# A change to a kernel

A Trainium2 kernel in raw Bass. Each change is traced through the code before it is run; then its result is given, and at the end why.

## The inputs

From the reference program:

~~~python
D_MODEL = 1024
BATCH = 1
SEQ = 1024
DEPTH = 2
CTX_LEN = 256
GRID_W = 64
D_BRANCH = D_MODEL // 2
N_EVEN = (DEPTH + 1) // 2
N_ODD = DEPTH // 2
POOL_WINDOWS = (2, 4, 8, 16)
POOL_GROUP = D_BRANCH // len(POOL_WINDOWS)
SHORT_CONV_W = 3
RWKV_HEAD = 64
RWKV_HEADS = D_BRANCH // RWKV_HEAD
D_DECAY_LORA = 32
D_AAA_LORA = 32
D_GATE_LORA = 96
CONF_CONV_W = 31
EVEN_IN = 6 * D_BRANCH
ODD_IN = 8 * D_BRANCH
NORM_EPS = 1e-6
LNX_EPS = 64e-5
CONF_LN_EPS = 1e-5
_first_inputs = first_inputs
_narrow_inputs = first_inputs
DEPTH_2 = 1
N_ATT_HEADS = 8
ATT_HEAD_DIM = 64
ATT_WIDTH = N_ATT_HEADS * ATT_HEAD_DIM
KV_LATENT = 128
IDX_HEADS = 4
IDX_DIM = 64
TOPK_MAX = 256
Q_BLOCK = 128
N_MLP_GROUPS = 8
MLP_GROUP_DIM = 64
MLP_WIDTH = N_MLP_GROUPS * MLP_GROUP_DIM
CHUNK = 128
MIX_WIDTH = ATT_WIDTH + MLP_WIDTH
D_FF = 2816
DEEPNORM_ALPHA = float((2 * DEPTH_2) ** 0.25)
DEEPNORM_BETA = float((8 * DEPTH_2) ** -0.25)
LN_EPS = 1e-5
_first_inputs_2 = second_inputs
def setup_inputs(seed=0):
    out = dict(first_inputs(seed))
    for name, value in second_inputs(seed + 1).items():
        if name != "x":
            out[name + "_2"] = value
    return out
def setup_inputs(seed=0):
    import zlib
    import numpy as np
    out = dict(_drawn_inputs(seed))
    spreads = {}
    factors = {'kv_norm_g_2': 2.745}
    for name, (base, spread) in spreads.items():
        noise = np.random.default_rng([zlib.crc32(name.encode()), seed]).standard_normal(out[name].shape)
        drawn = base * np.exp(spread * noise) if base else spread * noise
        out[name] = __import__('jax').numpy.asarray(drawn.astype(out[name].dtype))
    for name, factor in factors.items():
        out[name] = (out[name] * factor).astype(out[name].dtype)
    return out
~~~

## The kernel

This version passes the check below. Parts that the changes do not touch are left out, as marked.

~~~python
from contextlib import ExitStack, contextmanager
import itertools
import concourse.bass as bass
import numpy as np
from concourse import mybir
P = 128
D = 1024
KD = D // P
SEQ = 1024
CTX = 256
T = SEQ + CTX
DB = 512
JB = DB // P
LINE = 64
PAD_T = SEQ + 2 + CTX
# ... lines 16 to 22 left out
MAIN_CHUNKS = [(0, 512), (512, 512)]
# ... lines 24 to 27 left out
HALF = 64
# ... lines 29 to 42 left out
        self.base = 0
# ... lines 44 to 63 left out
def program(nc, A):
# ... lines 65 to 80 left out
    with root:
        def sb(ctx, name, shape):
            return ctx.enter_context(nc.sbuf_tensor(name, shape, fp32))
        def sem(name):
            return Sem(nc, root, name)
        def two_views(ctx, name, shape, dtypes=(fp32, fp32r)):
            at = -(-nc.sbuf_base // 32) * 32
            first = ctx.enter_context(nc.sbuf_tensor(name, shape, dtypes[0]))
            return first, nc.alloc_sbuf_tensor_at(name + "_again", shape, dtypes[1], offset=at)
        PS = root.enter_context(nc.psum_tensor("PS", [P, 8 * 512], fp32))
        def bank(b, n=512, at=0):
            return PS[:, b * 512 + at:b * 512 + at + n]
# ... lines 93 to 100 left out
        def v(name, j=0, n=1):
            return vec[:, VCOL[name] + j:VCOL[name] + j + n]
        dve_step, act_step, pool_step = sem("dve_step"), sem("act_step"), sem("pool_step")
# ... lines 104 to 113 left out
        landed = [sem(f"landed{s}") for s in range(4)]
        slot_in = [sem(f"slot_in{s}") for s in range(2)]
# ... lines 116 to 123 left out
            def _(pool):
                for q in credited:
                    pool.sem_inc(q.h, 1)
                    q.base += 1
                for e, i in EPS.items():
                    nc.gpsimd.memset(epsc[:, i:i + 1], e).then_inc(pool_step.h, 1)
                nc.gpsimd.memset(avg[:, :], 1.0 / D).then_inc(pool_step.h, 1)
        pool_step.base += 5
        STAT_BANKS = (6, 7, 2)
        squared, summed, totalled = sem("squared"), sem("summed"), sem("totalled")
# ... lines 134 to 183 left out
        sq_done, sum_done, std_done, norm_done, mean_done, cen_done = [
            sem(n) for n in ("sq_done", "sum_done", "std_done", "norm_done", "mean_done", "cen_done")]
        def eps_col(e):
            return epsc[:, EPS[e]:EPS[e] + 1]
        class Parts:
            def __init__(self, ctx, name, kt, width):
                self.high = ctx.enter_context(nc.sbuf_tensor(f"{name}_high", [P, kt, width], fp32r))
                self.low = ctx.enter_context(nc.sbuf_tensor(f"{name}_low", [P, kt, width], fp32r))
        def high_part(out, x):
            return nc.scalar.activation(out, x, ACT.Copy)
        def low_part(out, x, high):
            return nc.vector.tensor_tensor(out, x, high.bitcast(fp32), ALU.subtract)
        class Weights:
            def __init__(self, ctx, name, kt):
                self.raw, self.raw_rest = two_views(ctx, f"{name}_raw", [P, 2, kt, P])
                self.high = ctx.enter_context(nc.sbuf_tensor(f"{name}_wh", [P, 2, kt, P], fp32r))
# ... lines 200 to 236 left out
        rstd_ready, scaled, var_summed = sem("rstd_ready"), sem("scaled"), sem("var_summed")
# ... lines 238 to 495 left out
                    def _(sp):
                        for i, (gi, m) in enumerate(items):
                            if i >= 2 or not primed:
                                ring.load(sp, i // 2, i % 2, w_dram[m])
                            if i == 1:
                                head.on_sp(sp)
                        load_following(ring, sp, n_items, following)
                    @block.scalar
                    def _(act):
                        def finish(i):
                            gi, m = items[i]
                            if squares:
                                act.wait_ge(evacuated[i % 2].h, evacuated[i % 2].base + i // 2 + 1)
                                totals.square(act, gi, m)
                        steps = in_turn(n_items, lambda i: ring.cut_high(act, i // 2, i % 2), finish, primed, following)
                        head.lead_act(act)
                        next(steps)
                        head.on_act(act, [0])
                        for i, _ in enumerate(steps):
                            if i == 1:
                                head.on_act(act, range(1, len(chunks)))
                            norm.early_act(act, i, totalled.base)
# ... lines 518 to 572 left out
        def deepnorm_update(m, t, w, at, alpha=ALPHA):
            x = xT[:, m, t:t + w]
            return nc.vector.scalar_tensor_tensor(x, x, alpha, PS[:, at:at + w], ALU.mult, ALU.add)
        def in_e_stage(ring, parts, head, following):
# ... lines 577 to 579 left out
            PW = (SEQ // LINE) * LW + CTX + 16
# ... lines 581 to 639 left out
                    def _(pool):
                        nc.gpsimd.memset(pad[:, :], 0.0).then_inc(pool_step.h, 1)
# ... lines 642 to 822 left out
        conv_done, conf_done, y_ready = sem("conv_done"), sem("conf_done"), sem("y_ready")
        def mix_stage(u_first):
# ... lines 825 to 830 left out
            with ExitStack() as ctx:
# ... lines 832 to 846 left out
                heads_in = sb(ctx, "heads_in", [P, JB, COPIES])
                heads_out = sb(ctx, "heads_out", [COPIES, JB, P])
# ... lines 849 to 879 left out
                M = {n: sem("mx_" + n).h for n in names}
# ... lines 881 to 1153 left out
        def scan_stage():
            NC = P // HALF
# ... lines 1156 to 1168 left out
            with ExitStack() as ctx:
                tin = sb(ctx, "scan_tin", [P, 12, JB, P])
                AR = sb(ctx, "AR", [P, 2, 2, JB, NC, 2, HALF])
# ... lines 1172 to 1215 left out
                with nc.Block("scan") as block:
# ... lines 1217 to 1253 left out
                    def _(dve):
                        link = Link(dve, dve_step)
                        r, k_, vv, kk, ld, aa = range(6)
                        def decays(g, p, ds):
                            if g == 0:
                                dve.wait_ge(reset_in.h, reset_in.base + 16)
                                dve.wait_ge(pool_step.h, pool_step.base + 1)
# ... lines 1261 to 1290 left out
                        def operands(g, p):
                            if g:
                                dve.wait_ge(scan_in_sem.h, g * LOADS + scan_in_sem.base)
                            else:
                                dve.wait_ge(pool_step.h, pool_step.base + 4)
# ... lines 1296 to 1328 left out
                        def body(g, p, out):
# ... lines 1330 to 1340 left out
                            def pairs_turned(c, b):
                                src = PS[:, b * 512:(b + 2) * 512].rearrange("p (u t) -> p u t", t=HALF)
# ... lines 1343 to 1408 left out
                    def _(act):
# ... lines 1410 to 1425 left out
                        def identities():
                            act.wait_ge(loaded.h, loaded.base + 16)
                            act.wait_ge(pool_step.h, pool_step.base + 2)
# ... lines 1429 to 1439 left out
                        def body(g, p, out):
                            last = g == LAST
                            exps = [iter(()) if last else exponentials(g + 1, 1 - p, d) for d in range(2)]
                            def move(dst, src, done, n, ready):
                                act.wait_ge(S[done], n)
                                nc.scalar.activation(dst, src, ACT.Copy).then_inc(S[ready], 1)
# ... lines 1446 to 1494 left out
                    def _(pool):
                        def join_values(g):
                            if g:
                                pool.wait_ge(scan_in_sem.h, g * LOADS + scan_in_sem.base)
                            else:
                                pool.wait_ge(rkv_in.h, rkv_in.base + 32)
                            for d in range(2):
                                for c in range(NC):
                                    nc.gpsimd.tensor_copy(Vc[:, :, c, d], tin[:, 6 * d + 2, :, tokens(c, d)])\
                                        .then_inc(S["v_ready"], 1)
                        for n, x in enumerate((plog[:, :, :, :, :, :], LMB[:, :, :, :], LMK[:, :, :, :], ST[:, :, :, :])):
                            nc.gpsimd.memset(x, 0.0).then_inc(pool_step.h, 1)
                        join_values(0)
                        def body(g, p, out):
                            if g != LAST:
                                join_values(g + 1)
                        all_turns(body)
                    @block.tensor
                    def _(pe):
                        def turn_over(g, p, lo, hi):
# ... lines 1515 to 1518 left out
                            for n in range(lo, hi):
# ... lines 1520 to 1522 left out
                                for j in range(JB):
                                    src = (Vc[:, j], AR[:, p, 0, j], Bc[:, j], Kc[:, j])[m][:, c]
# ... lines 1525 to 1528 left out
                        def body(g, p, out):
# ... lines 1530 to 1545 left out
                            def spread(place, src, lhsT, rhs_, done):
                                for j, h, d in units:
                                    u, at = unit_at(j, h), halves[src(h, d)]
                                    b, n, to = place(h, d)
                                    ins = nc.tensor.matmul(bank(b, HALF, (n + j) * HALF)[halves[to]], lhsT[at, u],
                                                           rhs_[at, u], start=True, stop=True)
                                    if j == JB - 1:
                                        ins.then_inc(S[done], 1)
# ... lines 1554 to 1606 left out
                            def across(b, lhsT, rhs_, done, inc, start=True, stop=True, begin=False, at=0):
                                for j, h, d in units:
                                    hp = halves[h]
                                    ins = nc.tensor.matmul(bank(b + d, HALF, at + j * HALF)[hp], lhsT(j, h, d), rhs_(j, h, d),
                                                           start=start if not begin else j == 0, stop=stop,
                                                           skip_group_check=True)
                                    if inc and j == JB - 1:
                                        ins.then_inc(S[done], 1)
                            for c in range(NC):
                                end = last_turn and c == NC - 1
# ... lines 1617 to 1630 left out
                                if out is not None:
# ... lines 1632 to 1635 left out
                                    for j, h, d in units:
                                        hp = halves[h]
                                        ins = nc.tensor.matmul(bank(o_bank + d, HALF, c * 256 + j * HALF)[hp], ST[hp, d, j],
                                                               AR[hp, p, 1, j, c, d], start=j == 0,
                                                               stop=False, skip_group_check=True)
# ... lines 1641 to 1647 left out
                                if not end:
# ... lines 1649 to 1652 left out
                                if not end:
# ... lines 1654 to 1669 left out
                q.base += 16 * (LAST + 1)
            akk_in.base += 64
            rkv_in.base += 32
            slot_in[0].base += LOADS * LAST
            pool_step.base += 4
            stored[0].base += 32 * MAIN_TURNS
            o_ready.base += 4 * MAIN_TURNS
# ... lines 1677 to 1695 stand in the diff
                    def _(sp):
                        for j in range(JB):
                            for n in (OF, OB):
# ... lines 1699 to 1710 stand in the diff
                        def centred(j):
                            pe.wait_ge(rows_added.h, rows_added.base + j + 2)
                            if j >= 2:
                                pe.wait_ge(rows_kept.h, rows_kept.base + 2 * j - 2)
                            for c, (t, w) in enumerate(MAIN_CHUNKS):
                                last = nc.tensor.matmul(bank(2 * (j % 2) + c), centre[:, :], tin[:, j, OF, t:t + w], start=True,
                                                        stop=True)
# ... lines 1718 to 1743 stand in the diff
                        for j in range(JB):
                            dve.wait_ge(row_in[j].h, row_in[j].base + 32)
                            nc.vector.tensor_tensor(tin[:, j, OF], tin[:, j, OF], tin[:, j, OB], ALU.add)\
# ... lines 1747 to 1765 stand in the diff
                        for j in range(JB):
                            act.wait_ge(rows_centred.h, rows_centred.base + j + 1)
                            rows = PS[:, j % 2 * 1024:j % 2 * 1024 + SEQ]
                            if j >= 2:
                                act.wait_ge(heads_summed.h, heads_summed.base + j - 1)
                            nc.scalar.activation(sq[:, j % 2], rows, ACT.Square).then_inc(rows_kept.h, 1)
                            nc.scalar.activation(o[:, j], rows, ACT.Copy, scale=v("lnx_g", j)).then_inc(rows_kept.h, 1)
# ... lines 1773 to 1795 stand in the diff
            tiles += [(at + j, "shift", j) for at in (4, 8, 12) for j in range(JB)]
            tiles += [(j, "plain", j) for j in range(JB)]
            return tiles + [(ZC_AT + j, "silu", j) for j in range(JB)] + [(ZD_AT + j, "out", j) for j in range(JB)]
        def in_o_stage(ring, parts, head, u_first):
            HALF_TAPS = 15
            TAPS = 2 * HALF_TAPS + 1
            TAPS_A_TILE = 6
            tiles = in_o_order()
# ... lines 1804 to 1809 left out
            def chunks_of(m):
                return ALL_CHUNKS if tiles[m][0] < 12 else MAIN_CHUNKS
# ... lines 1812 to 1817 left out
            with ExitStack() as ctx:
# ... lines 1819 to 1824 left out
                def psum(m):
                    return PS[:, m % 2 * 1536:m % 2 * 1536 + span(m)]
                with nc.Block("in_o") as block:
                    @block.sync
                    def _(sp):
                        for m in range(2, n_tiles):
                            ring.load(sp, m // 2, m % 2, A["in_o"][tiles[m][0]])
                        for m, (tile, kind, j) in enumerate(tiles):
                            if kind == "plain" and j < U_AHEAD:
                                sp.wait_ge(stored[m % 2].h, stored[m % 2].base + 16 * (stores_ahead(m) + 1))
                                sp.dma_start(u_first[:, j], u_pad[j]).then_inc(landed[j].h, 16)
                    @block.gpsimd
                    def _(pool):
                        nc.gpsimd.memset(zpad[:, :, 0:1], 0.0)
                        nc.gpsimd.memset(zpad[:, :, SEQ + 1:SEQ + 3], 0.0)
                        nc.gpsimd.memset(zpad[:, :, PAD_T + 1:PAD_T + 2], 0.0).then_inc(pool_step.h, 1)
# ... lines 1841 to 1875 left out
                    def _(act):
                        def finish(m):
# ... lines 1878 to 1889 left out
                            if m == 2 * JB:
                                act.wait_ge(evacuated[1].h, evacuated[1].base + JB)
                                act.wait_ge(pool_step.h, pool_step.base + 1)
# ... lines 1893 to 1900 left out
                            if kind == "out":
                                act.wait_ge(y_ready.h, y_ready.base + j + 1)
# ... lines 1903 to 1905 left out
                            if kind == "shift":
                                mu = SHIFTED[tile // JB][1]
                                nc.scalar.activation(zmix[:, s], zpad[:, s, 1:PAD_T + 1], ACT.Copy,
                                                     scale=mu_rest[:, mu * 4 + j:mu * 4 + j + 1]).then_inc(rested.h, 1)
# ... lines 1910 to 1921 left out
                        for m, _ in enumerate(steps):
                            if m == MEAN_AFTER:
                                for c, (t, w) in enumerate(MAIN_CHUNKS):
                                    for j in range(JB):
                                        act.wait_ge(cen_done.h, cen_done.base + c * JB + j + 1)
                                        nc.scalar.activation(h[:, j, t:t + w], cv[:, j, t:t + w], ACT.Square)\
                                            .then_inc(sq_done.h, 1)
                            if m == VAR_AFTER:
                                for c in range(2):
                                    act.wait_ge(sum_done.h, sum_done.base + c + 1)
                                    nc.scalar.activation(cstd[:, c], bank(VAR_BANKS[c]), ACT.Sqrt, scale=float(D) / DB,
                                                         bias=eps_col(1e-5)).then_inc(std_done.h, 1)
# ... lines 1934 to 1943 left out
                    def _(dve):
# ... lines 1945 to 1972 left out
                        def finish(m):
# ... lines 1974 to 1983 left out
                            elif kind == "out":
# ... lines 1985 to 1988 left out
                                nc.vector.tensor_tensor(x, x, cv[:, j, :], ALU.mult).then_inc(y_ready.h, 1)
# ... lines 1990 to 1994 left out
                        for m, _ in enumerate(steps):
# ... lines 1996 to 2001 left out
                            if m == MEAN_AFTER:
                                assert taken == TAPS * JB
                                dve.wait_ge(conv_done.h, conv_done.base + TAPS * JB)
                                for c, (t, w) in enumerate(MAIN_CHUNKS):
                                    dve.wait_ge(mean_done.h, mean_done.base + c + 1)
                                    for j in range(JB):
                                        x = cv[:, j, t:t + w]
                                        nc.vector.scalar_tensor_tensor(x, bank(MEAN_BANKS[c]), -float(D) / DB, x,
                                                                       ALU.mult, ALU.add).then_inc(cen_done.h, 1)
                            if m == VAR_AFTER:
                                for c, (t, w) in enumerate(MAIN_CHUNKS):
                                    dve.wait_ge(std_done.h, std_done.base + c + 1)
                                    nc.vector.reciprocal(cstd[:, c], cstd[:, c]).then_inc(rstd_ready.h, 1)
                                    dve.wait_ge(rstd_ready.h, rstd_ready.base + 3 + c + 1)
                                    dve.wait_ge(cen_done.h, cen_done.base + JB * (c + 1))
# ... lines 2017 to 2038 left out
        def ffn_stage(name, ring, w_up, w_down, head, norm, is_last, following):
# ... lines 2040 to 2084 left out
            with ExitStack() as ctx:
                xh = ctx.enter_context(nc.sbuf_tensor(f"{name}_x_high", [P, 7, KH, 512], fp32r))
# ... lines 2087 to 2156 left out
                with nc.Block(name) as block:
# ... lines 2158 to 2193 left out
                    def _(pool):
                        def sums(q):
                            done = sums_done.base + 4 * (q - N_PLAIN)
                            pool.wait_ge(raw_in[q % 2].h, raw_in[q % 2].base + 64 * ((q - N_PLAIN) // 2 + 1))
                            a11, a12, a21, a22 = (slot(q, w) for w in ("A11", "A12", "S3", "A22"))
                            s1, s2, s4 = (slot(q, w) for w in ("S1", "S2", "S4"))
                            await_slot(pool, q, "S1")
                            nc.gpsimd.tensor_tensor(s1, a21, a22, ALU.add).then_inc(sums_done.h, 1)
                            await_slot(pool, q, "S2")
                            pool.wait_ge(sums_done.h, done + 1)
                            nc.gpsimd.tensor_tensor(s2, s1, a11, ALU.subtract).then_inc(sums_done.h, 1)
                            nc.gpsimd.tensor_tensor(a21, a11, a21, ALU.subtract).then_inc(sums_done.h, 1)
                            await_slot(pool, q, "S4")
                            pool.wait_ge(sums_done.h, done + 2)
                            nc.gpsimd.tensor_tensor(s4, a12, s2, ALU.subtract).then_inc(sums_done.h, 1)
                        sums(2)
                        for q in range(3, KF):
                            sums(q)
# ... lines 2212 to 2304 left out
                    def _(act):
                        def x_part(o, i, n):
                            high, bias = row(xh, o, i), row_bias(o, i)
# ... lines 2308 to 2606 left out
        def mixer_stage(mT, ring, head, following):
            NQ, NH = SEQ // P, 8
# ... lines 2609 to 2634 left out
            with ExitStack() as mixer:
# ... lines 2636 to 2685 left out
                with ExitStack() as ctx:
# ... lines 2687 to 2707 left out
                        return {"gate": mT[:, tile % 8 % 4 + 4, :], "value": vz[:, tile % 4, :], "latent": cT[:, :],
                                "query": mT[:, tile % 4, :]}[kind]
                    with nc.Block("in_2") as block:
                        @block.sync
                        def _(sp):
                            sp.dma_start(tri, A["tri"]).then_inc(S["mx_loaded"], 16)
                            sp.dma_start(neg, A["neg"]).then_inc(S["mx_loaded"], 16)
                            for half in range(2):
                                sp.dma_start(bsb[64 * half:64 * half + 64], A["gmlp_bs"][half].to_broadcast([64, 4, P]))\
                                    .then_inc(S["mx_loaded"], 16)
                            for m in range(n_tiles):
                                if m >= 2:
                                    ring.load(sp, m // 2, m % 2, A["w_in"][tiles[m][1]])
                                if m == 2:
                                    sp.wait_ge(evacuated[0].h, evacuated[0].base + 1)
                                    sp.dma_start(mT[64:P, 3, :], mT[0:64, 2, :]).then_inc(S["ki_doubled"], 16)
                                    sp.dma_start(scratch(4, 4), A["gmlp_ws"].rearrange("p (k g) t -> p k (g t)", g=2))\
                                        .then_inc(S["mx_loaded"], 16)
                            sp.wait_ge(w_low[0].h, w_low[0].base + n_tiles // 2)
                            sp.dma_start(uk, A["w_uk"].rearrange("p h d -> p (h d)")).then_inc(S["a_weights"], 16)
                            sp.dma_start(uv, A["w_uv"].rearrange("p h d -> p (h d)")).then_inc(S["a_weights"], 16)
                        @block.gpsimd
                        def _(pool):
                            head.on_pool(pool)
# ... lines 2732 to 2819 left out
                        def _(act):
# ... lines 2821 to 2854 left out
                            for m, _ in enumerate(steps):
# ... lines 2856 to 2874 left out
                                if m == KV_AFTER:
                                    for c in range(2):
                                        act.wait_ge(S["c_summed"], c + 1)
                                        nc.scalar.activation(std[:, c], bank(KV_BANKS[c]), ACT.Sqrt, scale=float(D) / P,
                                                             bias=eps_col(1e-5)).then_inc(S["c_std"], 1)
# ... lines 2880 to 2885 left out
                        def _(dve):
# ... lines 2887 to 2915 left out
                            for m, _ in enumerate(steps):
# ... lines 2917 to 2949 left out
                                if m == KV_AFTER + 1:
                                    for c, (t, w) in enumerate(MAIN_CHUNKS):
                                        dve.wait_ge(S["c_std"], c + 1)
                                        nc.vector.reciprocal(std[:, c], std[:, c]).then_inc(S["c_rstd"], 1)
# ... lines 2954 to 2969 left out
                spread = xT[:, 6:8, SEQ:T]
                def heads_out(j):
# ... lines 2972 to 3014 left out
                with nc.Block("attention") as block:
                    @block.sync
                    def _(sp):
                        sp.dma_start(causal[:, P:2 * P], A["later"]).then_inc(S["a_loaded"], 16)
                        sp.dma_start(xT[0:NH, 4:6, SEQ:T], A["heads_out"].rearrange("h (k j) t -> h k (j t)", k=2))\
                            .then_inc(S["a_loaded"], 16)
                        sp.wait_ge(S["a_keys"], NH // 2)
                        load_following(ring, sp, 0, following)
                    @block.tensor
                    def _(pe):
# ... lines 3025 to 3048 left out
                        def value(p):
# ... lines 3050 to 3053 left out
                            for k in range(b + 1):
                                for i in range(2):
                                    last = nc.tensor.matmul(bank(6 + b % 2, P, j * P)[64 * i:64 * i + 64],
                                                            vt[:, k, (2 * j + i) * 64:(2 * j + i) * 64 + 64],
                                                            pT[:, p % 2, k, i, :], start=k == 0, stop=k == b,
                                                            skip_group_check=True)
# ... lines 3060 to 3086 left out
                        pe.wait_ge(S["a_keys_ready"], NH // 2)
# ... lines 3088 to 3105 left out
                    def _(pool):
                        nc.gpsimd.memset(causal[:, 0:P], 0.0)
                        nc.gpsimd.memset(one_row[:, :], 1.0).then_inc(S["a_filled"], 1)
                    @block.scalar
                    def _(act):
# ... lines 3111 to 3113 left out
                        for j in range(NH // 2):
                            act.wait_ge(S["a_keys"], j + 1)
                            nc.scalar.activation(keys[:, j, :], PS[:, (4 + 2 * (j % 2)) * 512:(6 + 2 * (j % 2)) * 512], ACT.Copy,
                                                 scale=-0.125).then_inc(S["a_keys_ready"], 1)
# ... lines 3118 to 3127 left out
                        def exponent(n):
# ... lines 3129 to 3134 left out
                            nc.scalar.activation(pr[:, at:at + w], sm[:, at:at + w], ACT.Exp, bias=mn[:, n % 4:n % 4 + 1],
                                                 scale=-1.0, accum_out=rs[:, b % 2, h:h + 1]).then_inc(S["a_exp"], 1)
                        def inverse_turned(b):
                            t = place["turned", b, 0]
                            act.wait_ge(S["a_transposed"], t + 1)
                            nc.scalar.activation(rT[:, :], bank(4 + t % 2, P)[0:NH], ACT.Copy).then_inc(S["a_turned"], 1)
# ... lines 3141 to 3164 left out
                    def _(dve):
# ... lines 3166 to 3209 left out
                        def add(n):
                            b, at = n // NH, row_at(n)
                            w = (b + 1) * P
                            bias = scores(b) if b in selected else causal[:, 2 * P - w:2 * P]
# ... lines 3214 to 3220 left out
                        def invert(b):
                            dve.wait_ge(S["a_exp"], NH * b + NH)
                            nc.vector.reciprocal(rs[:, b % 2, :], rs[:, b % 2, :]).then_inc(S["a_inverse"], 1)
                        def rescale(b):
                            dve.wait_ge(S["a_value"], NH // 2 * (b + 1))
                            dve.wait_ge(S["a_turned"], place["spread", b, 0] + 1)
# ... lines 3227 to 3258 left out
        def mod_cols(w):
            scale, shift, _ = mods[w]
# ... lines 3261 to 3263 left out
        def setup_stage(ring, norm, first_tiles):
# ... lines 3265 to 3267 left out
            with ExitStack() as ctx:
# ... lines 3269 to 3274 left out
                rows_cleared, rows_made, rows_kept, cols_made = mean_done, cen_done, cen_ready, sq_ready
                with nc.Block("setup") as block:
                    @block.sync
                    def _(sp):
                        def load_ada(n):
                            ks = slice(n * pair_k, (n + 1) * pair_k)
                            sp.dma_start(ada[:, ks], A["ada_first"][:, ks]).then_inc(ada_in[n].h, 16)
                        sp.dma_start(vec[:, :], A["vecs"]).then_inc(consts_in.h, 16)
                        sp.dma_start(xT[:, :, SEQ:T], A["ctx"]).then_inc(ctx_in.h, 16)
                        for n in range(PIECES):
                            ks = slice(n * pair_k, (n + 1) * pair_k)
                            sp.dma_start(xT[:, ks, 0:SEQ], A["x"][:, ks]).then_inc(x_in[n].h, 16)
                        load_ada(0)
                        load_ada(1)
                        sp.dma_start(ident[:, :], A["ident"]).then_inc(ident_in.h, 16)
                        for m in range(2):
                            ring.load(sp, 0, m, first_tiles[m])
                        load_ada(2)
                        load_ada(3)
                    @block.scalar
                    def _(act):
                        act.wait_ge(consts_in.h, consts_in.base + 16)
                        nc.scalar.activation(cs[:, :, :], vec[:, VCOL["c"]:VCOL["c"] + 2 * KD].rearrange("p (w k) -> p w k", w=2),
                                             ACT.Silu).then_inc(act_step.h, 1)
                        act.wait_ge(ctx_in.h, ctx_in.base + 16)
                        for n in range(KD):
                            if n % pair_k == 0:
                                act.wait_ge(x_in[n // pair_k].h, x_in[n // pair_k].base + 16)
                            totals.square(act, 0, n)
                        for m in range(2):
                            ring.cut_high(act, 0, m)
                        act.wait_ge(totalled.h, totalled.base + len(ALL_CHUNKS))
                        norm.lead_act(act)
                        act.wait_ge(rows_made.h, rows_made.base + 1)
                        nc.scalar.activation(mod_rows[:, :], bank(ROWS_BANK), ACT.Copy).then_inc(rows_kept.h, 1)
                    @block.tensor
                    def _(pe):
                        def mod_products(n):
                            pe.wait_ge(ada_in[n].h, ada_in[n].base + 16)
                            for k in range(n * pair_k, (n + 1) * pair_k):
                                for q in range(4):
                                    last = nc.tensor.matmul(bank(ROWS_BANK)[32 * q:32 * q + 2], cs[:, :, k],
                                                            ada[:, k, q * 512:q * 512 + 512], start=k == 0, stop=k == KD - 1,
                                                            skip_group_check=True)
# ... lines 3319 to 3323 left out
                        pe.wait_ge(pool_step.h, pool_step.base)
# ... lines 3325 to 3328 left out
                        pe.wait_ge(rows_kept.h, rows_kept.base + 1)
# ... lines 3330 to 3333 left out
                    def _(dve):
# ... lines 3335 to 3348 left out
                        scale, shift, gate = mods["e"]
# ... lines 3350 to 3376 left out
        with ExitStack() as seam:
            norm_o = Norm(sb(seam, "norm_o_std", [P, 3, 512]), "norm_o", ALL_CHUNKS, 1e-6, False, *mod_cols("o"), False, 1)
            with ExitStack() as even:
                yT = sb(even, "yT_e", [P, KD, T])
                combine_stage("out_e", ring, A["out_e"], yT, ALL_CHUNKS, [(0,), (1, 2)], gated_update(mods["e"][2]), True, norm_o,
# ... lines 3382 to 3389 left out
        with ExitStack() as seam:
            std = sb(seam, "norm_std", [P, 2, 512])
            ring = Weights(seam, "ring_b", KD)
            final_norm = Norm(std, "final_norm", MAIN_CHUNKS, 1e-6, False, lambda k, c: v("final_g", k), None, True, 1)
            with ExitStack() as odd:
                yT = sb(odd, "yT", [P, KD, SEQ])
                rwkv_out_stage(yT, ring, A["out_o"])
                combine_stage("out_o", ring, A["out_o"], yT, MAIN_CHUNKS, BY_CHUNK, gated_update(mods["o"][2]), True, final_norm,
                              True, A["ffn1_up"])
            ln1 = Norm(std, "ln1", MAIN_CHUNKS, 1e-5, True, lambda k, c: v("ln1_g_2", k), lambda k, c: v("ln1_b_2", k), True, 1)
            ffn_stage("ffn1", ring, A["ffn1_up"], A["ffn1_down"], final_norm, ln1, False, [A["w_in"][7], A["w_in"][5]])
            ln2 = Norm(std, "ln2", MAIN_CHUNKS, 1e-5, True, lambda k, c: v("ln2_g_2", k), lambda k, c: v("ln2_b_2", k), True, 1)
            with ExitStack() as mixer:
                mT = sb(mixer, "mT", [P, KD, SEQ])
                mixer_stage(mT, ring, ln1, A["w_out"])
                combine_stage("out_2", ring, A["w_out"], mT, MAIN_CHUNKS, BY_CHUNK, deepnorm_update, False, ln2, True, A["ffn2_up"])
            ln3 = Norm(std, "ln3", MAIN_CHUNKS, 1e-5, True, lambda k, c: v("ln3_g_2", k), lambda k, c: v("ln3_b_2", k), True, 1)
            ffn_stage("ffn2", ring, A["ffn2_up"], A["ffn2_down"], ln2, ln3, True, None)
def constants():
    i = np.arange(P)
    same_head = (i[:, None] // 64 == i[None, :] // 64)
    before = (i[:, None] < i[None, :])
    eye = np.eye(P)
    heads = np.zeros((P, JB, 2 * JB))
    for j in range(JB):
        heads[i, j, 2 * j + i // 64] = 1
# ... lines 3416 to 3421 stand in the diff
    row, col = h[:, None], h[None, :]
    both = lambda m: np.concatenate([m, m.T]) * 1.0
    lower = [((row >> lv) % 2 == 1) & ((col >> lv) == (row >> lv) - 1) for lv in range(N_LEVELS)]
    eye64 = row == col
    masks = [both(row < col), both((row < col) | eye64), both(lower[0].T), both(eye64)]
    masks += [both(lower[1] | eye64)]
    masks += [both(x | eye64) for m in lower[2:] for x in (m, m.T)]
    counts = []
    for w in POOL_WINDOWS:
        for length in (LINE, CTX):
            t = np.arange(length)
            lo, hi = np.clip(t - w // 2, 0, length), np.clip(t - w // 2 + w, 0, length)
            counts.append(1.0 / (hi - lo))
# ... lines 3435 to 3441 stand in the diff
def kernel(**inputs):
    import concourse.bacc as bacc
    from concourse.bass_utils import run_bass_kernel_spmd
    g = {k: np.asarray(a) for k, a in inputs.items()}
    def tiles(w, order=None):
        k, n = w.shape
        t = w.reshape(k // P, P, n // P, P).transpose(2, 1, 0, 3)
# ... lines 3449 to 3453 left out
    a = {"vecs": np.concatenate([columns(g[n]) for n, _ in VECS], axis=1)}
# ... lines 3455 to 3458 left out
    a["ada"] = np.concatenate([g["ada_w_e"][0][:, 2 * D:], g["ada_w_o"][0]], axis=1).T.reshape(32, P, D)
    a["c_rows"] = np.stack([g["c"][0], g["c_ctx"]])[None]
# ... lines 3461 to 3465 left out
    a["low1"] = by_k(np.concatenate([g[n][0, d] for n in ("w1", "a1") for d in range(2)], axis=1))
    a["low2"] = np.concatenate([g[n][0, d] for n in ("w2", "a2") for d in range(2)], axis=0)
    a["low1_g"], a["low2_g"] = by_k(g["g1"][0]), g["g2"][0]
    for n in (1, 2):
        up = [tiles(g[f"ffn{n}_w{m}_2"][0]) for m in (1, 3)]
        a[f"ffn{n}_up"] = np.stack(up, axis=1).reshape(2 * KF, P, KD, P)
        a[f"ffn{n}_down"] = g[f"ffn{n}_w2_2"][0].reshape(KF, P, D)
    w_in = g["w_in_2"][0]
    pad = np.zeros((D, IN_TILES_2 * P - w_in.shape[1]), w_in.dtype)
    a["w_in"] = tiles(np.concatenate([w_in[:, :964], pad, w_in[:, 964:]], axis=1))
# ... lines 3476 to 3484 left out
    A = {n: nc.dram_tensor("in_" + n, x.shape, fp32, kind="ExternalInput").ap() for n, x in a.items()}
# ... lines 3486 to 3490 left out
~~~

## The check

Each version is built for the chip and then run in the instruction-level simulator with its race detector on. The run must end, and the outputs must be finite and agree with the reference within bounds. A version can fail by a data race, a semaphore race, a deadlock, NaN or inf, wrong values, a read of memory that it has not written, or a refusal by the build. The simulator fills memory that was never written with NaN and refuses most reads of bytes that still belong to an earlier tile.

## Change 1, to the kernel above

~~~diff
--- before.py
+++ after.py
@@ -1677,19 +1677,22 @@
         def rwkv_out_stage(yT, ring, following):
             OF, OB, BON, GZ = range(4)
             NH = 2 * JB
-            turns = [(c, j) for c in range(2) for j in range(JB)]
-            row_in, side_in = landed, slot_in
+            RO_W, RO_CHUNKS = 256, 4
+            ROWS = RO_CHUNKS * NH
+            SPREAD_AT = (6, 0, 2, 4)
+            row_in, side_in = landed, slot_in + [squared, scaled]
             rows_added, rows_centred, rows_kept, heads_summed = norm_done, mean_done, sq_done, sum_done
-            heads_spread, rows_scaled = cen_done, y_ready
+            heads_spread, rows_gated = cen_done, y_ready
             with ExitStack() as ctx:
                 tin = sb(ctx, "ro_tin", [P, JB, 4, SEQ])
                 o = sb(ctx, "ro_o", [P, JB, SEQ])
                 sq = sb(ctx, "ro_sq", [P, 2, SEQ])
-                rstd = sb(ctx, "ro_rstd", [NH, SEQ])
+                rstd, rstd_rest = two_views(ctx, "ro_rstd", [ROWS, RO_W])
+                rstd_high = ctx.enter_context(nc.sbuf_tensor("ro_rstd_high", [ROWS, RO_W], fp32r))
                 centre = sb(ctx, "ro_centre", [P, P])
                 head_ones = sb(ctx, "ro_head_ones", [P, P])
-                heads_in = sb(ctx, "ro_heads_in", [P, JB, NH])
-                heads_out = sb(ctx, "ro_heads_out", [NH, JB, P])
+                heads_in = sb(ctx, "ro_heads_in", [P, JB, RO_CHUNKS, ROWS])
+                heads_out, heads_out_r = two_views(ctx, "ro_heads_out", [ROWS, JB, RO_CHUNKS, P])
                 heads_in_place = sem("ro_heads")
                 with nc.Block("rwkv_out") as block:
                     @block.sync
@@ -1699,12 +1702,12 @@
                                 sp.dma_start(tin[:, j, n], scan_out[n][:, j]).then_inc(row_in[j].h, 16)
                             if j == 0:
                                 sp.dma_start(head_ones[:, :], A["head_ones"]).then_inc(heads_in_place.h, 16)
-                                sp.dma_start(heads_in[:, :, :], A["heads_in"]).then_inc(heads_in_place.h, 16)
-                                sp.dma_start(heads_out[:, :, :], A["heads_out"]).then_inc(heads_in_place.h, 16)
+                                sp.dma_start(heads_in[:, :, :, :], A["heads_in_4"]).then_inc(heads_in_place.h, 16)
+                                sp.dma_start(heads_out[:, :, :, :], A["heads_out_4"]).then_inc(heads_in_place.h, 16)
                         load_following(ring, sp, 0, following)
                         for j in range(JB):
                             for n, src in ((BON, bonus_o[j]), (GZ, gate_o[j])):
-                                sp.dma_start(tin[:, j, n], src).then_inc(side_in[j // 2].h, 16)
+                                sp.dma_start(tin[:, j, n], src).then_inc(side_in[j].h, 16)
                         sp.dma_start(yT[:, JB:2 * JB, :], conf_out[:].rearrange("j p t -> p j t")).then_inc(loaded.h, 16)
                     @block.tensor
                     def _(pe):
@@ -1718,26 +1721,43 @@
                             last.then_inc(rows_centred.h, 1)
                         def squares_summed(j):
                             pe.wait_ge(rows_kept.h, rows_kept.base + 2 * j + 2)
-                            for c, (t, w) in enumerate(MAIN_CHUNKS):
-                                last = nc.tensor.matmul(bank(4 + c)[0:NH], heads_in[:, j, :], sq[:, j % 2, t:t + w],
-                                                        start=j == 0, stop=j == JB - 1, skip_group_check=True)
+                            for c in range(RO_CHUNKS):
+                                last = nc.tensor.matmul(bank(5, RO_W)[0:ROWS], heads_in[:, j, c, :],
+                                                        sq[:, j % 2, c * RO_W:c * RO_W + RO_W],
+                                                        start=j == 0 and c == 0, stop=j == JB - 1 and c == RO_CHUNKS - 1)
                             last.then_inc(heads_summed.h, 1)
+                        def spread(j):
+                            for c in range(RO_CHUNKS):
+                                out = bank(SPREAD_AT[j] + c // 2, RO_W, c % 2 * RO_W)
+                                nc.tensor.matmul(out, heads_out_r[:, j, c, :], rstd_high[:, :], start=True, stop=False)
+                                last = nc.tensor.matmul(out, heads_out_r[:, j, c, :], rstd_rest[:, :], start=False, stop=True)
+                            last.then_inc(heads_spread.h, 1)
                         pe.wait_ge(heads_in_place.h, 48)
                         centred(0)
                         for j in range(1, JB):
                             centred(j)
                             squares_summed(j - 1)
                         squares_summed(JB - 1)
-                        for n, (c, j) in enumerate(turns):
-                            t, w = MAIN_CHUNKS[c]
-                            pe.wait_ge(rstd_ready.h, rstd_ready.base + c + 1)
-                            if n >= 2:
-                                pe.wait_ge(rows_scaled.h, rows_scaled.base + n - 1)
-                            nc.tensor.matmul(bank(6 + n % 2), heads_out[:, j, :], rstd[:, t:t + w], start=True, stop=True)\
-                                .then_inc(heads_spread.h, 1)
+                        pe.wait_ge(rows_kept.h, rows_kept.base + 2 * JB)
+                        pe.wait_ge(std_done.h, std_done.base + 1)
+                        pe.wait_ge(pool_step.h, pool_step.base + 1)
+                        pe.wait_ge(rstd_ready.h, rstd_ready.base + 1)
+                        for j in range(JB):
+                            spread(j)
+                    @block.gpsimd
+                    def _(pool):
+                        pool.wait_ge(heads_in_place.h, 48)
+                        nc.gpsimd.tensor_copy(heads_out_r[:, :, :, :], heads_out[:, :, :, :]).then_inc(pool_step.h, 1)
                     @block.vector
                     def _(dve):
                         link = Link(dve, dve_step)
+                        def gate_early(j):
+                            o_row, bon_row, gate = o[:, j], tin[:, j, BON], tin[:, j, GZ]
+                            dve.wait_ge(side_in[j].h, side_in[j].base + 32)
+                            nc.vector.scalar_tensor_tensor(bon_row, bon_row, v("lnx_b", j), gate, ALU.add, ALU.mult)\
+                                .then_inc(rows_gated.h, 1)
+                            dve.wait_ge(rows_kept.h, rows_kept.base + 2 * j + 2)
+                            nc.vector.tensor_tensor(o_row, o_row, gate, ALU.mult).then_inc(rows_gated.h, 1)
                         dve.wait_ge(heads_in_place.h, 48)
                         nc.vector.scalar_tensor_tensor(centre[:, :], head_ones[:, :], -1.0 / 64, ident[:, :], ALU.mult,
                                                        ALU.add).then_inc(rows_added.h, 1)
@@ -1747,19 +1767,20 @@
                                 .then_inc(rows_added.h, 1)
                         for m in range(2):
                             ring.cut_low(dve, 0, m)
-                        for c, (t, w) in enumerate(MAIN_CHUNKS):
-                            dve.wait_ge(std_done.h, std_done.base + c + 1)
-                            nc.vector.reciprocal(rstd[:, t:t + w], rstd[:, t:t + w]).then_inc(rstd_ready.h, 1)
-                        for n, (c, j) in enumerate(turns):
-                            t, w = MAIN_CHUNKS[c]
-                            x = o[:, j, t:t + w]
-                            dve.wait_ge(heads_spread.h, heads_spread.base + n + 1)
-                            dve.wait_ge(rows_kept.h, rows_kept.base + 2 * j + 2)
-                            nc.vector.tensor_tensor(x, x, bank(6 + n % 2), ALU.mult).then_inc(rows_scaled.h, 1)
-                            dve.wait_ge(rows_scaled.h, rows_scaled.base + n + 1)
-                            dve.wait_ge(side_in[j // 2].h, side_in[j // 2].base + 64)
-                            link(nc.vector.scalar_tensor_tensor(x, x, v("lnx_b", j), tin[:, j, BON, t:t + w], ALU.add, ALU.add))
-                            link(nc.vector.tensor_tensor(yT[:, j, t:t + w], x, tin[:, j, GZ, t:t + w], ALU.mult))
+                        gate_early(0)
+                        gate_early(1)
+                        dve.wait_ge(std_done.h, std_done.base + 1)
+                        link(nc.vector.reciprocal(rstd[:, :], rstd[:, :]))
+                        link(nc.vector.tensor_copy(rstd_high[:, :], rstd[:, :]))
+                        low_part(rstd_rest[:, :], rstd[:, :], rstd_high[:, :]).then_inc(rstd_ready.h, 1)
+                        gate_early(2)
+                        gate_early(3)
+                        for j in range(JB):
+                            at = SPREAD_AT[j] * 512
+                            dve.wait_ge(heads_spread.h, heads_spread.base + j + 1)
+                            dve.wait_ge(rows_gated.h, rows_gated.base + 2 * j + 2)
+                            link(nc.vector.tensor_tensor(o[:, j], o[:, j], PS[:, at:at + SEQ], ALU.mult))
+                            link(nc.vector.tensor_tensor(yT[:, j, 0:SEQ], o[:, j], tin[:, j, BON], ALU.add))
                         link.end()
                     @block.scalar
                     def _(act):
@@ -1773,23 +1794,23 @@
                         for m in range(2):
                             ring.cut_high(act, 0, m)
                         act.wait_ge(heads_summed.h, heads_summed.base + JB)
-                        for c, (t, w) in enumerate(MAIN_CHUNKS):
-                            nc.scalar.activation(rstd[:, t:t + w], bank(4 + c)[0:NH], ACT.Sqrt, scale=1.0 / 64,
-                                                 bias=eps_col(64e-5)[0:NH]).then_inc(std_done.h, 1)
+                        nc.scalar.activation(rstd[:, :], bank(5, RO_W)[0:ROWS], ACT.Sqrt, scale=1.0 / 64,
+                                             bias=eps_col(64e-5)[0:ROWS]).then_inc(std_done.h, 1)
                         act.wait_ge(loaded.h, loaded.base + 16)
             loaded.base += 16
             for q in row_in:
                 q.base += 32
             for q in side_in:
-                q.base += 64
+                q.base += 32
             rows_added.base += JB + 1
             rows_centred.base += JB
             rows_kept.base += 2 * JB
             heads_summed.base += JB
-            std_done.base += 2
-            rstd_ready.base += 2
-            heads_spread.base += 2 * JB
-            rows_scaled.base += 2 * JB
+            std_done.base += 1
+            rstd_ready.base += 1
+            heads_spread.base += JB
+            rows_gated.base += 2 * JB
+            pool_step.base += 1
         def in_o_order():
             P1_AT, P2_AT, ZC_AT, ZD_AT = 20, 24, 16, 28
             tiles = [(at + j, kind, j) for j in range(JB) for at, kind in ((P2_AT, "gate"), (P1_AT, "conv"))]
@@ -3416,6 +3437,9 @@
     heads_3 = np.zeros((P, JB, 64 + 2 * JB))
     for at in (0, 32, 64):
         heads_3[:, :, at:at + 2 * JB] = heads
+    heads_4 = np.zeros((P, JB, 4, 4 * 2 * JB))
+    for c in range(4):
+        heads_4[:, :, c, c * 2 * JB:(c + 1) * 2 * JB] = heads
     reset = np.ones((P, JB, P))
     reset[:, :, 0::HALF] = 0
     h = np.arange(HALF)
@@ -3435,7 +3459,8 @@
     counts = np.concatenate(counts).reshape(1, JB, LINE + CTX)
     f = lambda a: np.ascontiguousarray(np.asarray(a, np.float32))
     return {"ident": f(eye), "head_ones": f(same_head), "tri": f(before + eye),
-            "heads_in": f(heads), "heads_out": f(heads.transpose(2, 1, 0)),
+            "heads_in_4": f(heads_4), "heads_out_4": f(heads_4.transpose(3, 1, 2, 0)),
+            "heads_out": f(heads.transpose(2, 1, 0)),
             "heads_in_3": f(heads_3), "heads_out_3": f(heads_3.transpose(2, 1, 0)),
             "neg": f(np.where(before, NEG, 0.0)), "later": f(np.where(before, -NEG, 0.0)), "reset": f(reset), "masks": f(np.stack(masks, axis=1)),
             "inv_count": f(np.broadcast_to(counts, (P, JB, LINE + CTX)))}
~~~

### Trace

1. Diff, in order.
- Constants: `RO_W, RO_CHUNKS = 256, 4`, `ROWS` = 4·8 = 32, `SPREAD_AT = (6, 0, 2, 4)`. `side_in` grows from 2 to 4 semaphores, taking `squared` and `scaled`; `rows_scaled`, the stage's name for `y_ready`, is renamed `rows_gated`.
- Tensors: `rstd`/`rstd_rest` are two views of [32, 256], with a new `rstd_high`; `heads_in` is [P,4,4,32]; `heads_out`/`heads_out_r` are two views of [32,4,4,128].
- SP: loads `heads_in_4` and `heads_out_4`; side loads now use one semaphore per j.
- PE: sums go to bank 5 rows 0..31; `spread` writes two banks per j.
- Pool: an in-place copy of `heads_out` into `heads_out_r`, raising `pool_step`.
- DVE: `gate_early`, a split reciprocal, and a new final pair of operations.
- ACT: one Sqrt. Then base updates, and the host constants.

2. Do the shapes agree with the host data? `heads_4` is [P,4,4,32], and chunk c fills columns 8c..8c+7 with `heads`. It matches `heads_in` [P,JB,4,ROWS]. `heads_4.transpose(3, 1, 2, 0)` is [32,4,4,128], matching `heads_out`. The key `heads_in` disappears while `heads_out` stays, and attention still loads `A["heads_out"]`. The load for `mix_stage`'s own `heads_in` is in lines left out; its width `COPIES` points to the kept `heads_in_3` form, though the printed lines do not show it.

3. Sums. For j=0, c=0 the matmul has lhsT [128,32] and rhs [128,256], with output bank 5, 32 partitions, 256 columns and start=True. The next 15 have start=False, and stop falls at j=3, c=3. Row 8c+2j+h receives nonzero weights only from (j, c); other products add 0. Could `centred`, interleaved between them, clear the accumulation bits? It writes banks `2 * (j % 2) + c`, which are 0..3. The Trainium skill's PSUM page says a first matmul clears only its own bank in the quadrants written, so bank 5 is left alone. The 32 rows are a whole quadrant, all written.

4. Sqrt. ACT waits `heads_summed` at base+4, after the last of the 16, then reads `bank(5, RO_W)[0:ROWS]` and writes all of `rstd`. `eps_col(64e-5)[0:ROWS]` matches the 32 partitions. Sums of squares plus eps are positive, so the reciprocal is finite.

5. Reciprocal chain. `link(nc.vector.reciprocal(...))`, then `link(nc.vector.tensor_copy(rstd_high, rstd))`, then `low_part(rstd_rest, rstd, rstd_high)`, which is not linked. Does the third wait for the second? The body of `Link` is left out. The instruction is already emitted when `link` receives it, and the old code's `link(stt)` followed by `link(tt)` on the same `x` needs the wait inside the first call. So the wait follows each linked instruction, ahead of the next one. `low_part` reads `rstd` and writes the same bytes element by element, as one instruction of equal 4-byte shape with two tensor inputs, so no half-split mode applies. It raises `rstd_ready` by 1, and PE waits base+1.

6. Spread operands. `heads_out_r` is the fp32r name of the bytes the DMA wrote. Pool waits `heads_in_place` 48, all three DMAs in full, then copies in place and raises `pool_step`; PE waits `pool_step.base + 1`. The copy keeps each lane in its own partition, and the values are 0 or 1. Both matmul operands are fp32r and both sit on partitions 0..31. Nothing else in the block increments `pool_step`, and its base rises by 1 afterwards. Whether the builder accepts a Pool copy as a rounding producer is not printed; an ordinary output conversion on an SBUF tensor is legal for that engine.

7. Spread banks.
- j=0 writes 6 and 7; this block uses them nowhere else.
- j=1 and j=2 write 0..3, last read by ACT's Square and Copy. PE waits `rows_kept.base + 2 * JB` = 8, after both reads for j=3.
- j=3 writes 4 and 5. Bank 5 was read by Sqrt, and PE waits `std_done.base + 1`.

Within one bank, c=0 uses columns 0..255 and c=1 uses 256..511. The second start clears bits, but the first group has already had its rest added, and data is not cleared. DVE reads banks `at`..`at+1023` only after `heads_spread` j+1, carried by the last matmul of that j. PE never returns to those banks, and matmuls complete in program order.

8. Side loads. Each j has two DMAs of 16 on its own semaphore, and the wait is base+32, the full total. The bases rise by 32 each, replacing 64 on two. Can an ordinary increment of `squared` or `scaled` meet the wait? The printed rwkv_out lines raise neither otherwise, and the DMAs complete before DVE passes, hence before the block ends. The Trainium skill advises a dedicated DMA semaphore that is 0 at its first DMA use; here two carry earlier engine increments. Full counts are measured from a base, so the arithmetic is right provided those bases are kept exact elsewhere, in lines left out. `final_norm` is constructed before this stage, but this stage already moved `std_done` and `rstd_ready` in the passing version, which points to late reading of bases.

9. Arithmetic. Old: (o·r + b + bon)·g. `gate_early`: bon ← (bon+b)·g and o ← o·g. Final: o·r, then + bon. Identical algebra, and high plus rest keeps the precision of r.

10. `gate_early` ordering. For j=0 the o multiply waits `rows_kept` 2, the second ACT increment for that row; for j=3 it waits 8. ACT's increments come in order. Centring reads OF, not BON or GZ. The final pair for j waits `rows_gated` 2j+2: 2 at j=0 and 8 at j=3, covering both DVE writes. The product is linked before the sum reads `o[:, j]`.

11. Deadlock? DVE blocks in `gate_early(0)` before the reciprocal, but its waits come from SP loads and ACT rows. ACT rows depend on `rows_centred` and `heads_summed`, which PE issues from DVE's earlier `rows_added` (5 increments). SP's side loads follow `load_following`, whose waits are unprinted but can rest at most on the cuts, and `cut_low` comes before `gate_early`. No cycle is visible. The removed PE wait on `rows_scaled` guarded reuse of banks 6 and 7, and each bank is now spread into only once.

12. Space. Removed: 4096+128+2048 = 6272 bytes per partition. Added: 1024+1024+2048+8192 = 12288. Growth is 6016 bytes. Visible neighbours: tin 65536, o 16384, sq 8192, centre and head_ones 1024, yT 32768, std 4096. Root buffers and parts of the ring are left out, so no total can be formed; this stays a residual risk.

13. Base updates: `std_done` 1, `rstd_ready` 1, `heads_spread` 4, `rows_gated` 8, `pool_step` 1. Each equals its increments.

14. Weighing: no fault was found in the printed lines. The riskiest new access is spread(3) writing bank 5 over the sums, closed by `pe.wait_ge(std_done.h, std_done.base + 1)`. The remaining doubts are space and the shared `squared`/`scaled` bookkeeping. The forecast is a pass.

Verdict before the run: it passes the check (chance of passing: 77 in 100).

### Result

The version passed the check. It also gave the right result on a Trainium2 chip.

## Why change 1 passed

A near version failed with a data race:

~~~text
PsumBankConflict: PSUM bank conflict (core 0): PE WRITE(PS) and the earlier PE WRITE(PS) both use PSUM bank 6, partitions 0-31, and nothing orders them: the earlier instruction is PE instruction #12126 and engine PE is only synchronized with PE instructions through #12124. PSUM collision: two Tensor Engine matmuls from different row tiles (stationary operands at SBUF partitions 0 and 32, tiling mode 32x128) write the same PSUM bank quadrant (partitions 0-127 and 0-127) without ordering. The PE array runs different row tiles of one tiling mode concurrently; on trn2 this is NRT error 1004 (PSUM_COLLISION) at 4 or more fp32 columns per matmul and silently wrong sums at 1-2 columns.
[cut]
~~~

From that version to this one (the hunks that bear on the fault; 3 others are left out):

~~~diff
--- before.py
+++ after.py
@@ -1679,5 +1679,5 @@
             NH = 2 * JB
             RO_W, RO_CHUNKS = 256, 4
-            COPIES = 32 * (RO_CHUNKS - 1) + NH
+            ROWS = RO_CHUNKS * NH
             SPREAD_AT = (6, 0, 2, 4)
             row_in, side_in = landed, slot_in + [squared, scaled]
@@ -1688,10 +1688,10 @@
                 o = sb(ctx, "ro_o", [P, JB, SEQ])
                 sq = sb(ctx, "ro_sq", [P, 2, SEQ])
-                rstd, rstd_rest = two_views(ctx, "ro_rstd", [COPIES, RO_W])
-                rstd_high = ctx.enter_context(nc.sbuf_tensor("ro_rstd_high", [COPIES, RO_W], fp32r))
+                rstd, rstd_rest = two_views(ctx, "ro_rstd", [ROWS, RO_W])
+                rstd_high = ctx.enter_context(nc.sbuf_tensor("ro_rstd_high", [ROWS, RO_W], fp32r))
                 centre = sb(ctx, "ro_centre", [P, P])
                 head_ones = sb(ctx, "ro_head_ones", [P, P])
-                heads_in = sb(ctx, "ro_heads_in", [P, JB, COPIES])
-                heads_out, heads_out_r = two_views(ctx, "ro_heads_out", [COPIES, JB, P])
+                heads_in = sb(ctx, "ro_heads_in", [P, JB, RO_CHUNKS, ROWS])
+                heads_out, heads_out_r = two_views(ctx, "ro_heads_out", [ROWS, JB, RO_CHUNKS, P])
                 heads_in_place = sem("ro_heads")
                 with nc.Block("rwkv_out") as block:
@@ -1723,14 +1723,13 @@
                             pe.wait_ge(rows_kept.h, rows_kept.base + 2 * j + 2)
                             for c in range(RO_CHUNKS):
-                                at, end = 32 * c, min(32 * c + 32, COPIES)
-                                last = nc.tensor.matmul(bank(5, RO_W)[at:end], heads_in[:, j, at:end],
-                                                        sq[:, j % 2, c * RO_W:c * RO_W + RO_W], start=j == 0,
-                                                        stop=j == JB - 1, skip_group_check=True)
+                                last = nc.tensor.matmul(bank(5, RO_W)[0:ROWS], heads_in[:, j, c, :],
+                                                        sq[:, j % 2, c * RO_W:c * RO_W + RO_W],
+                                                        start=j == 0 and c == 0, stop=j == JB - 1 and c == RO_CHUNKS - 1)
                             last.then_inc(heads_summed.h, 1)
                         def spread(j):
-                            for n, c in enumerate((0, 2, 1, 3)):
-                                at, out = slice(32 * c, 32 * c + NH), bank(SPREAD_AT[j] + c // 2, RO_W, c % 2 * RO_W)
-                                nc.tensor.matmul(out, heads_out_r[at, j, :], rstd_high[at, :], start=True, stop=False)
-                                last = nc.tensor.matmul(out, heads_out_r[at, j, :], rstd_rest[at, :], start=False, stop=True)
+                            for c in range(RO_CHUNKS):
+                                out = bank(SPREAD_AT[j] + c // 2, RO_W, c % 2 * RO_W)
+                                nc.tensor.matmul(out, heads_out_r[:, j, c, :], rstd_high[:, :], start=True, stop=False)
+                                last = nc.tensor.matmul(out, heads_out_r[:, j, c, :], rstd_rest[:, :], start=False, stop=True)
                             last.then_inc(heads_spread.h, 1)
                         pe.wait_ge(heads_in_place.h, 48)
@@ -3439,7 +3438,7 @@
     for at in (0, 32, 64):
         heads_3[:, :, at:at + 2 * JB] = heads
-    heads_4 = np.zeros((P, JB, 96 + 2 * JB))
-    for at in (0, 32, 64, 96):
-        heads_4[:, :, at:at + 2 * JB] = heads
+    heads_4 = np.zeros((P, JB, 4, 4 * 2 * JB))
+    for c in range(4):
+        heads_4[:, :, c, c * 2 * JB:(c + 1) * 2 * JB] = heads
     reset = np.ones((P, JB, P))
     reset[:, :, 0::HALF] = 0
@@ -3461,5 +3460,5 @@
     f = lambda a: np.ascontiguousarray(np.asarray(a, np.float32))
     return {"ident": f(eye), "head_ones": f(same_head), "tri": f(before + eye),
-            "heads_in_4": f(heads_4), "heads_out_4": f(heads_4.transpose(2, 1, 0)),
+            "heads_in_4": f(heads_4), "heads_out_4": f(heads_4.transpose(3, 1, 2, 0)),
             "heads_out": f(heads.transpose(2, 1, 0)),
             "heads_in_3": f(heads_3), "heads_out_3": f(heads_3.transpose(2, 1, 0)),
~~~

The easiest place to break was `spread`, where two chunks share each bank: `bank(SPREAD_AT[j] + c // 2, RO_W, c % 2 * RO_W)` puts c=0 and c=1 of j=0 in bank 6.

The near version took both operands at `slice(32 * c, 32 * c + NH)`, so c=0 sat at partition 0 and c=1 at partition 32: two row tiles. Its order (0, 2, 1, 3) put only c=2, bound for bank 7, between them, with no wait. The message names bank 6 and partitions 0 and 32, so the pair is likely a c=0 and a c=1 matmul of j=0.

The rule, in the message and in the Trainium skill's PSUM page, is that different row tiles of one tiling mode may not write the same PSUM bank quadrant at the same time, and software must order them. Disjoint columns do not help.

Here `heads_out_r[:, j, c, :]` and `rstd_high[:, :]` or `rstd_rest[:, :]` cover all 32 rows from partition 0 for every c. One row tile is used, and issue order on TensorE suffices. The zeros of `heads_4` select the chunk: only rows 8c to 8c+7 of its transpose are nonzero. This version ran correctly on a chip; a chip run of the near version is not shown.

The trace in hindsight. No step that bears on the result was false. Step 7 has a slip of wording: `at` to `at+1023` are columns of `PS`, which make up two banks, not banks. Step 6 states the deciding fact, that both operands sit "on partitions 0..31", but ties it to no row-tile rule. Step 7 clears the bank shared by c=0 and c=1 through accumulation bits only, and uses "matmuls complete in program order" for DVE's read; neither would have cleared the near version, whose matmuls also stood in program order. So the pass was reached with its main risk closed only in part.

Recounted: 16 sum matmuls, growth of 6016 bytes, `rows_gated` 8. Steps 2, 5, 8 and 11 leaned on left-out lines (`mix_stage`'s load, `Link`, other bases, `load_following`). The result settles the open doubts for the runs made: space fits, the shared `squared` and `scaled` hold, and the builder accepts the Pool copy.

To carry over. When small matmuls are packed into one PSUM bank, check the SBUF start partition of each stationary operand: different row tiles of one tiling mode writing the same PSUM bank quadrant need an ordering between them even for disjoint columns, while one row tile does not.
